# A change to a kernel

A Trainium2 kernel in Tile. Each change is traced through the code before it is run; then its result is given, and at the end why.

## The inputs

From the reference program:

~~~python
D_MODEL = 1024
BATCH = 1
SEQ = 512
DEPTH = 1
HEAD_DIM = 64
SB_HEADS = 8
DIL_PAIRS = ((128, 1), (512, 4), (2048, 16))
DIL_HEADS_PER_GROUP = 4
DIL_HEADS = DIL_HEADS_PER_GROUP * len(DIL_PAIRS)
SB_WIDTH = SB_HEADS * HEAD_DIM
DIL_WIDTH = DIL_HEADS * HEAD_DIM
DIL_OUT_WIDTH = DIL_HEADS_PER_GROUP * HEAD_DIM
IN_WIDTH = 3 * SB_WIDTH + 3 * DIL_WIDTH + 2 * D_MODEL
D_FF = ((8 * D_MODEL + 3 * 256 - 1) // (3 * 256)) * 256
Q_BLOCK = 128
RMS_EPS = 1e-6
ALIBI_MAX_BIAS = 8.0
SPLITS = tuple(int(c) for c in np.cumsum([SB_WIDTH, SB_WIDTH, SB_WIDTH, DIL_WIDTH, DIL_WIDTH, DIL_WIDTH, D_MODEL]))
kernel_name = "hybrid_stickbreak_dilated_gated"
_drawn_inputs = setup_inputs
def setup_inputs(seed: int = 0) -> dict:
    key = jax.random.key(seed)
    ks = jax.random.split(key, 11)
    f32 = jnp.float32
    def nrm(k, shape, fan_in):
        return jax.random.normal(k, shape, f32) * (fan_in ** -0.5)
    return {
        "x": jax.random.normal(ks[0], (BATCH, SEQ, D_MODEL), f32),
        "norm_mix_g": 1.0 + 0.01 * jax.random.normal(ks[1], (DEPTH, D_MODEL), f32),
        "w_in": nrm(ks[2], (DEPTH, D_MODEL, IN_WIDTH), D_MODEL),
        "w_sb_up": nrm(ks[3], (DEPTH, SB_WIDTH, D_MODEL), SB_WIDTH),
        "w_dil_up": nrm(ks[4], (DEPTH, DIL_OUT_WIDTH, D_MODEL), DIL_OUT_WIDTH),
        "w_out": nrm(ks[5], (DEPTH, D_MODEL, D_MODEL), D_MODEL),
        "norm_ffn_g": 1.0 + 0.01 * jax.random.normal(ks[6], (DEPTH, D_MODEL), f32),
        "w_ffn_in": nrm(ks[7], (DEPTH, D_MODEL, 2 * D_FF), D_MODEL),
        "w_ffn_out": nrm(ks[8], (DEPTH, D_FF, D_MODEL), D_FF),
        "norm_final_g": 1.0 + 0.01 * jax.random.normal(ks[9], (D_MODEL,), f32),
    }
def setup_inputs(seed=0):
    import zlib
    import numpy as np
    out = dict(_drawn_inputs(seed))
    spreads = {}
    factors = {'norm_mix_g': 8.0, 'norm_ffn_g': 7.821, 'norm_final_g': 5.701}
    for name, (base, spread) in spreads.items():
        noise = np.random.default_rng([zlib.crc32(name.encode()), seed]).standard_normal(out[name].shape)
        drawn = base * np.exp(spread * noise) if base else spread * noise
        out[name] = __import__('jax').numpy.asarray(drawn.astype(out[name].dtype))
    for name, factor in factors.items():
        out[name] = (out[name] * factor).astype(out[name].dtype)
    return out
~~~

## The kernel

This version passes the check below.

~~~python
import math
from contextlib import ExitStack, nullcontext
import concourse.bass as bass
import concourse.bass_isa as bass_isa
import concourse.tile as tile
from concourse import mybir
from concourse._compat import with_exitstack
from concourse.masks import make_identity
F32 = mybir.dt.float32
F32R = mybir.dt.float32r
BF16 = mybir.dt.bfloat16
AF = mybir.ActivationFunctionType
ALU = mybir.AluOpType
P = 128
S = 512
D = 1024
KD = D // P
DFF = 2816
KF = DFF // P
EPS = 1e-6
NEG = -(2.0 ** 100)
NOSYNC = mybir.DependencyInfo(mybir.DependencyClass.NoSync, mybir.DependencyReason.SCHED_ONLY)
BANKS = {"proj": 2, "att": 5, "o": 1}
RAW, NT, NR, NQ, NS = 3, 10, 9, 16, 10
@with_exitstack
def trunk_kernel(ctx, tc, xT, gains, w_in, w_up, w_o, w_f, w_d, bias, out):
    nc = tc.nc
    V, A, G, T = nc.vector, nc.scalar, nc.gpsimd, nc.tensor
    cp = ctx.enter_context(tc.tile_pool(name="cp", bufs=1))
    wp = ctx.enter_context(tc.tile_pool(name="wp", bufs=3))
    xp = ctx.enter_context(tc.tile_pool(name="xp", bufs=1))
    pp = ctx.enter_context(tc.tile_pool(name="pp", bufs=2, space=bass.MemoryType.PSUM))
    def bank(tag, name):
        return pp.tile([P, S], F32, tag=tag, name=name, bufs=BANKS[tag])
    warm = cp.tile([P, P], BF16)
    V.memset(warm, 0.0)
    pw = bank("o", "warm")
    for _ in range(9):
        T.matmul(pw, warm, warm.unsqueeze(1).to_broadcast([P, 4, P]), start=True, stop=True)
    A.preload_act_table_set("natural_log_exp_and_others")
    chunks = []
    def add_chunks(ap, n, per):
        for i in range(n):
            chunks.append((ap[i], per))
    add_chunks(w_in, 46, 1024)
    add_chunks(w_up, 8, 768)
    add_chunks(w_o, 8, 1024)
    add_chunks(w_f, 44, 1024)
    for f in range(KD):
        for o, n in ((0, 1024), (1024, 1024), (2048, 768)):
            chunks.append((w_d[f][:, o:o + n], n))
    raws, parts = {}, {}
    state = {"dma": 0, "split": 0}
    def dma_chunk(i):
        ap, n = chunks[i]
        r = wp.tile([P, 1024], F32, tag="raw", name=f"raw{i}", bufs=RAW)
        nc.sync.dma_start(out=r[:, :n], in_=ap)
        raws[i] = r
    def split_chunk(i):
        n = chunks[i][1]
        r = raws.pop(i)
        hi = wp.tile([P, 1024], F32R, tag="whi", name=f"whi{i}")
        lo = wp.tile([P, 1024], F32R, tag="wlo", name=f"wlo{i}")
        A.copy(hi[:, :n], r[:, :n])
        V.tensor_tensor(out=lo[:, :n], in0=r[:, :n], in1=hi[:, :n].bitcast(F32), op=ALU.subtract)
        parts[i] = (hi, lo)
    def weights(i, ahead=2):
        with tc.high_priority() if i > 4 else nullcontext():
            while state["split"] <= min(i + ahead, len(chunks) - 1):
                j = state["split"]
                while state["dma"] <= min(j + 2, len(chunks) - 1):
                    dma_chunk(state["dma"])
                    state["dma"] += 1
                split_chunk(j)
                state["split"] += 1
        return parts[i]
    def mm3(ps, shi, slo, mhi, mlo, first, last):
        T.matmul(ps, shi, mhi, start=first, stop=False)
        T.matmul(ps, shi, mlo, start=False, stop=False)
        T.matmul(ps, slo, mhi, start=False, stop=last)
    def split_to(hi, lo, src):
        A.copy(hi, src)
        V.tensor_tensor(out=lo, in0=src, in1=hi.bitcast(F32), op=ALU.subtract)
    xs, xh, xl = [], [], []
    sqp = ctx.enter_context(tc.tile_pool(name="sqp", bufs=2))
    gt = cp.tile([P, 24], F32)
    nc.gpsimd.dma_start(out=gt, in_=gains)
    def norm_split(k, x, gcol, hi, lo):
        g = gt[:, gcol + k:gcol + k + 1]
        i = A.mul(hi, x, g)
        V.scalar_tensor_tensor(out=lo, in0=x, scalar=g, in1=hi.bitcast(F32), op0=ALU.mult, op1=ALU.subtract)
        return i
    def norm_square(k, x, acc, name, after=None):
        sq = acc if k == 0 else sqp.tile([P, S], F32, tag="sq", name=f"sq{name}_{k}")
        i = A.activation(sq, x, AF.Square)
        if after is not None:
            tc.add_manual_dep(i.ins, after.ins.name, NOSYNC, reason="issue order")
        if k:
            G.tensor_tensor(out=acc, in0=acc, in1=sq, op=ALU.add)
    attp = tc.tile_pool(name="attp", bufs=1)
    ap_ = attp.__enter__()
    acc1 = cp.tile([P, S], F32, tag="acc", name="acc1")
    for i in range(2):
        raws[i] = wp.tile([P, 1024], F32, tag="raw", name=f"raw{i}", bufs=RAW)
        parts[i] = tuple(wp.tile([P, 1024], F32R, tag=f"w{t}", name=f"w{t}{i}") for t in ("hi", "lo"))
    state.update(dma=2, split=2)
    for k in range(KD):
        if k % 2 == 0:
            cs = slice(k * P, (k + 2) * P)
            for i in range(2):
                nc.sync.dma_start(out=raws[i][:, cs], in_=w_in[i][:, cs])
                if i == 0:
                    x = ap_.tile([P, S], F32, tag="t", name=f"x{k}", bufs=NT)
                    nc.sync.dma_start(out=x, in_=xT[k])
                    xs.append(x)
        else:
            x = ap_.tile([P, S], F32, tag="t", name=f"x{k}", bufs=NT)
            nc.sync.dma_start(out=x, in_=xT[k])
            xs.append(x)
    for k in range(KD):
        cs = slice(k * P, (k + 2) * P)
        if k % 2 == 0:
            split_to(parts[0][0][:, cs], parts[0][1][:, cs], raws[0][:, cs])
        hi = xp.tile([P, S], F32R, tag=f"xh{k}", name=f"xh{k}")
        lo = xp.tile([P, S], F32R, tag=f"xl{k}", name=f"xl{k}")
        last_split = norm_split(k, xs[k], 0, hi, lo)
        if k % 2 == 0:
            split_to(parts[1][0][:, cs], parts[1][1][:, cs], raws[1][:, cs])
        xh.append(hi)
        xl.append(lo)
    for k in range(KD):
        norm_square(k, xs[k], acc1, "1", last_split)
    ident = cp.tile([P, P], F32)
    make_identity(nc, ident)
    idb = cp.tile([P, P], BF16)
    V.tensor_copy(idb, ident)
    ones = cp.tile([P, P], F32)
    G.memset(ones, 1.0)
    mh = cp.tile([P, 8], F32)
    G.memset(mh, -0.5)
    tri0 = ap_.tile([P, S], F32, tag="t", name="tri0", bufs=NT)[:, :P]
    G.memset(tri0, -1.0)
    G.affine_select(out=tri0, in_=tri0, pattern=[[-1, P]], compare_op=ALU.is_ge, fill=0.0, base=0, channel_multiplier=1)
    tri = cp.tile([P, P], F32R)
    V.tensor_copy(tri, tri0)
    mask0 = ap_.tile([P, S], F32, tag="t", name="mask0", bufs=NT)[:, :2 * P].rearrange("p (a b) -> p a b", a=2)
    G.memset(mask0, NEG)
    G.affine_select(out=mask0, in_=mask0, pattern=[[0, 2], [-1, P]], compare_op=ALU.is_ge, fill=0.0, base=0, channel_multiplier=1)
    mask = cp.tile([P, 2, P], BF16)
    V.tensor_copy(mask, mask0)
    def blk(t, kind, c):
        if kind == 0:
            return t[:, c * P:(c + 1) * P]
        return t.rearrange("p (i c) -> p c i", c=4)[:, c, :]
    def row_factors(acc, sq, n, name):
        ps = bank("o" if name in "12" else "att", f"ss{name}")
        for t in (acc, sq):
            for j in range(n if t is not None else 0):
                T.matmul(ps[:, j:j + 1], blk(t, j // 4, j % 4), ones[:, 0:1], start=t is acc and j == 0,
                         stop=t is sq or sq is None, skip_group_check=True)
        ms = cp.tile([P, 8], F32, tag="ms", name=f"ms{name}")
        i = V.tensor_scalar(out=ms[:, :n], in0=ps[:, :n], scalar1=1.0 / D, scalar2=EPS, op0=ALU.mult, op1=ALU.add)
        r = cp.tile([P, 8], F32, tag="r", name=f"r{name}")
        G.tensor_tensor(out=r[:, :n], in0=ms[:, :n], in1=mh[:, :n], op=ALU.pow)
        return r, i
    def broadcast_rows(r, c0, n, name):
        dg = sqp.tile([P, S], F32, tag="sq", name=f"dg{name}")
        for c in range(n):
            d = dg[:, c * P:(c + 1) * P]
            if c % 2:
                A.mul(d, ident, r[:, c:c + 1])
            else:
                V.tensor_scalar_mul(d, ident, r[:, c:c + 1])
        ps = bank("o" if name in "12" else "att", f"rb{name}")
        T.matmul(ps[:, :n * P], ones, dg[:, :n * P], start=True, stop=True)
        return ps
    with tc.high_priority():
        r1, _ = row_factors(acc1, None, 8, "1")
        rbp = broadcast_rows(r1, 0, 4, "1")
        rb = cp.tile([P, S], F32, tag="rb", name="rb1")
        V.tensor_copy(rb, rbp)
    ci = [0]
    def next_weights(ahead=2):
        w = weights(ci[0], ahead)
        ci[0] += 1
        return w
    def product(ps, mh_, ml_, w, nk, first=True, last=True, k0=0):
        hi, lo = w
        for k in range(nk):
            cs = slice(k * P, (k + 1) * P)
            mm3(ps, hi[:, cs], lo[:, cs], mh_[k0 + k], ml_[k0 + k], first and k == 0, last and k == nk - 1)
    def proj_feature(name, scale=None, ps=None):
        if ps is None:
            ps = bank("proj", f"pj{name}")
            product(ps, xh, xl, next_weights(), KD)
        o = ap_.tile([P, S], F32, tag="qk", name=name, bufs=NQ)
        with tc.high_priority():
            if scale is None:
                V.tensor_tensor(out=o, in0=ps, in1=rb, op=ALU.mult)
            else:
                V.scalar_tensor_tensor(out=o, in0=ps, scalar=scale, in1=rb, op0=ALU.mult, op1=ALU.mult)
        return o
    def proj_token(name, kind, wide):
        v = ap_.tile([P, 4, wide], F32, tag=name, name=name)
        nk = 1024 // wide
        if wide == 512:
            banks = [bank("att", f"pv{name}{c}") for c in range(4)]
            order = [(j, c) for j in range(KD // nk) for c in range(4)]
            w = {}
        else:
            w = {0: next_weights(), 1: next_weights(1)}
            order = [(j, c) for c in range(4) for j in range(KD // nk)]
            banks = {}
        for j, c in order:
            if j not in w:
                w[j] = next_weights()
            if c not in banks if wide != 512 else False:
                banks[c] = bank("proj", f"pv{name}{c}")
            ps = banks[c][:, :wide]
            whi, wlo = w[j]
            for i in range(nk):
                k = j * nk + i
                cs = slice(i * wide, (i + 1) * wide)
                mm3(ps, blk(xh[k], kind, c), blk(xl[k], kind, c), whi[:, cs], wlo[:, cs], k == 0, k == KD - 1)
            if j == KD // nk - 1:
                with tc.high_priority():
                    A.mul(v[:, c, :], ps, r1[:, 4 * kind + c:4 * kind + c + 1])
        return v
    def tt(name):
        return ap_.tile([P, S], F32, tag="t", name=name, bufs=NT)
    def rt(name):
        return ap_.tile([P, S], F32R, tag="rr", name=name, bufs=NR)
    def stack(name):
        return ap_.tile([P, S], F32R, tag="st", name=name, bufs=NS)
    o_hi, o_lo = [], []
    def split_out(name, src):
        if name[0] == "s":
            hi = ap_.tile([P, S], F32R, tag=f"oh{name}", name=f"oh{name}")
            lo = ap_.tile([P, S], F32R, tag=f"ol{name}", name=f"ol{name}")
        else:
            hi, lo = stack(f"oh{name}"), stack(f"ol{name}")
        split_to(hi, lo, src)
        o_hi.append(hi)
        o_lo.append(lo)
    def sb_pair(n, q, k, v, hb):
        hs = [slice(0, 64), slice(64, 128)]
        ks, qa, qb = [], [], []
        for h in range(2):
            ks.append(stack(f"ks{n}{h}"))
            qa.append(stack(f"qa{n}{h}"))
            qb.append(stack(f"qb{n}{h}"))
            A.copy(ks[h][hs[0]], k[hs[h]])
            V.tensor_tensor(out=ks[h][hs[1]], in0=k[hs[h]], in1=ks[h][hs[0]].bitcast(F32), op=ALU.subtract)
            for r in hs:
                A.copy(qa[h][r], q[hs[h]])
                V.tensor_tensor(out=qb[h][r], in0=q[hs[h]], in1=qa[h][r].bitcast(F32), op=ALU.subtract)
        def score(ps, o, h, a, start):
            ps = ps[:, o:o + S - a * P]
            if a < 3:
                T.matmul(ps, ks[h][:, a * P:(a + 1) * P], qa[h][:, a * P:], start=start, stop=False, skip_group_check=True)
                T.matmul(ps, ks[h][:, a * P:(a + 1) * P], qb[h][:, a * P:], start=False, stop=False, skip_group_check=True)
            else:
                T.matmul(ps, k[hs[h], a * P:], q[hs[h], a * P:], start=start, stop=False, skip_group_check=True)
        def scores(name, parts, masked):
            ps = bank("att", f"z{n}{name}")
            for i, (h, a, o) in enumerate(parts):
                score(ps, o, h, a, i == 0)
            T.matmul(ps.rearrange("p (a b) -> p a b", b=P)[:, masked, :], idb, mask[:, :len(parts)], start=False, stop=False, skip_group_check=True)
            return ps
        def breaks(name, ps):
            t = tt(f"t{n}{name}")
            A.activation(t, ps, AF.Abs)
            A.activation(t, t, AF.Exp, scale=-1.0)
            A.activation(t, t, AF.Ln, bias=1.0)
            V.scalar_tensor_tensor(out=t, in0=ps, scalar=0.0, in1=t, op0=ALU.max, op1=ALU.add)
            hi, lo = rt(f"h{n}{name}"), rt(f"l{n}{name}")
            split_to(hi, lo, t)
            T.matmul(ps, tri, hi, start=False, stop=False, skip_group_check=True)
            T.matmul(ps, tri, lo, start=False, stop=True, skip_group_check=True)
            return ps, t
        def total(name, t):
            r = tt(f"r{n}{name}")
            G.partition_all_reduce(r, t, P, bass_isa.ReduceOp.add)
            return r
        def later(ps, t, cs, r):
            V.tensor_tensor(out=t[:, cs], in0=ps[:, cs], in1=r, op=ALU.subtract)
            A.activation(t[:, cs], t[:, cs], AF.Exp)
        def plain(ps, t, cols):
            v = lambda y: y.rearrange("p (a b) -> p a b", b=P)[:, cols, :]
            A.activation(v(t), v(ps), AF.Exp)
        z13 = [scores(f"x{h}", [(h, 1, 0), (h, 3, 384)], slice(0, 4, 3)) for h in range(2)]
        z2 = scores("y", [(0, 2, 0), (1, 2, 256)], slice(0, 4, 2))
        b13 = [breaks(f"x{h}", z13[h]) for h in range(2)]
        b2 = breaks("y", z2)
        r13 = [total(f"x{h}", b13[h][1]) for h in range(2)]
        r2 = total("y", b2[1])
        plain(*b2, slice(0, 4, 2))
        for h in range(2):
            o = 256 * h
            later(*b2, slice(o + 128, o + 256), r13[h][:, 384:512])
            G.tensor_tensor(out=r2[:, o + 128:o + 256], in0=r2[:, o + 128:o + 256], in1=r13[h][:, 384:512], op=ALU.add)
            plain(*b13[h], slice(0, 4, 3))
            later(*b13[h], slice(128, 384), r2[:, o:o + 256])
            G.tensor_tensor(out=r13[h][:, 128:384], in0=r13[h][:, 128:384], in1=r2[:, o:o + 256], op=ALU.add)
        z0 = [scores(f"z{h}", [(h, 0, 0)], slice(0, 1)) for h in range(2)]
        b0 = [breaks(f"z{h}", z0[h]) for h in range(2)]
        for h in range(2):
            plain(*b0[h], slice(0, 1))
            later(*b0[h], slice(128, 512), r13[h][:, 0:384])
        po = bank("o", f"o{n}")
        for a in range(4):
            for h in range(2):
                if a == 0:
                    m = b0[h][1]
                elif a == 1:
                    m = b13[h][1][:, 0:384]
                elif a == 2:
                    m = b2[1][:, 256 * h:256 * h + 256]
                else:
                    m = b13[h][1][:, 384:512]
                c = (hb + h) * 64
                T.matmul(po[hs[h], a * P:], v[:, a, c:c + 64], m, start=a == 0, stop=a == 3, skip_group_check=True)
        split_out(f"s{n}", po)
    def dil_pair(n, q, k, v):
        hs = [slice(0, 64), slice(64, 128)]
        ptiles = []
        for h in range(2):
            sl = 2 * n + h
            pr, tl = [], []
            for g in range(3):
                ps = bank("att", f"d{n}{h}{g}")
                for c in range(4):
                    T.matmul(blk(ps, g, c), blk(k[g][hs[h]], g, c), blk(q[g][hs[h]], g, c), start=True, stop=True)
                pr.append(ps)
            ps = bank("att", f"d{n}{h}3")
            for c in range(3):
                T.matmul(ps[:, (c + 1) * P:(c + 2) * P], blk(k[0][hs[h]], 0, c), blk(q[0][hs[h]], 0, c + 1), start=True, stop=True)
            pr.append(ps)
            for g in range(4):
                t = tt(f"p{n}{h}{g}")
                b = bt[:, sl, g, :]
                if g == 0:
                    vt = lambda y: y.rearrange("p (c i) -> p c i", c=4)
                    bb = b.unsqueeze(1).to_broadcast([P, 4, P])
                elif g < 3:
                    vt = lambda y: y.rearrange("p (i c) -> p i c", c=4)
                    bb = b.unsqueeze(2).to_broadcast([P, P, 4])
                else:
                    vt = lambda y: y[:, P:].rearrange("p (c i) -> p c i", c=3)
                    bb = b.unsqueeze(1).to_broadcast([P, 3, P])
                V.tensor_tensor(out=vt(t), in0=vt(pr[g]), in1=bb, op=ALU.add)
                tl.append(t)
            m = tt(f"m{n}{h}")
            V.tensor_tensor(out=m, in0=tl[0], in1=tl[1], op=ALU.max)
            V.tensor_tensor(out=m, in0=m, in1=tl[2], op=ALU.max)
            V.tensor_tensor(out=m[:, P:], in0=m[:, P:], in1=tl[3][:, P:], op=ALU.max)
            mb = tt(f"mb{n}{h}")
            G.partition_all_reduce(mb, m, P, bass_isa.ReduceOp.max)
            for g in range(4):
                s = slice(P if g == 3 else 0, S)
                V.tensor_tensor(out=tl[g][:, s], in0=tl[g][:, s], in1=mb[:, s], op=ALU.subtract)
                A.activation(tl[g][:, s], tl[g][:, s], AF.Exp)
            G.tensor_tensor(out=m, in0=tl[0], in1=tl[1], op=ALU.add)
            G.tensor_tensor(out=m, in0=m, in1=tl[2], op=ALU.add)
            G.tensor_tensor(out=m[:, P:], in0=m[:, P:], in1=tl[3][:, P:], op=ALU.add)
            ptiles.append((tl, m))
        pn = bank("o", f"n{n}")
        for g in range(3):
            for c in range(4):
                for h in range(2):
                    cl = (2 * n + h) * 64
                    T.matmul(blk(pn[hs[h]], g, c), v[g][:, c, cl:cl + 64], blk(ptiles[h][0][g], g, c),
                             start=g == 0 and c == 0, stop=False, skip_group_check=True)
        for c in range(3):
            for h in range(2):
                cl = (2 * n + h) * 64
                T.matmul(pn[hs[h], (c + 1) * P:(c + 2) * P], v[0][:, c, cl:cl + 64], ptiles[h][0][3][:, (c + 1) * P:(c + 2) * P],
                         start=False, stop=c == 2, skip_group_check=True)
        pl = bank("att", f"dl{n}")
        for h in range(2):
            T.matmul(pl[hs[h]], ones[:, :64], ptiles[h][1], start=True, stop=True)
        rl = tt(f"rl{n}")
        V.reciprocal(rl, pl)
        V.tensor_tensor(out=rl, in0=pn, in1=rl, op=ALU.mult)
        split_out(f"d{n}", rl)
    vs = None
    for n in range(4):
        first = [None, None]
        if n == 0:
            first = [bank("proj", f"first{i}") for i in range(2)]
            w = [next_weights(1 - i) for i in range(2)]
            for j in range(KD):
                for i in range(2):
                    cs = slice(j * P, (j + 1) * P)
                    mm3(first[i], w[i][0][:, cs], w[i][1][:, cs], xh[j], xl[j], j == 0, j == KD - 1)
        q = proj_feature(f"sq{n}", 0.125, first[0])
        k = proj_feature(f"sk{n}", None, first[1])
        if n == 0:
            vs = proj_token("vs", 0, 512)
        sb_pair(n, q, k, vs, 2 * n)
    bt = ap_.tile([P, 4, 512], F32, tag="vs", name="bt").rearrange("p a (b c) -> p a b c", b=4)
    nc.gpsimd.dma_start(out=bt.rearrange("p a b c -> p (a b c)"), in_=bias)
    qd, kd, vd = [], [], []
    for g in range(3):
        qd.append([proj_feature(f"dq{g}{i}", 0.125) for i in range(2)])
        kd.append([proj_feature(f"dk{g}{i}") for i in range(2)])
        if g == 0:
            vd.append(proj_token("vd0", 0, 256))
    v12 = proj_token("vd12", 1, 512)
    vd += [v12[:, :, 0:256], v12[:, :, 256:512]]
    for n in range(2):
        dil_pair(n, [t[n] for t in qd], [t[n] for t in kd], vd)
    gs, gd = [], []
    for f in range(KD):
        gs.append(proj_feature(f"gs{f}"))
        gd.append(proj_feature(f"gd{f}"))
    mhi, mlo = [], []
    for f in range(KD):
        whi, wlo = next_weights()
        p1 = bank("att", f"us{f}")
        product(p1, o_hi, o_lo, (whi, wlo), 4)
        p2 = bank("att", f"ud{f}")
        product(p2, o_hi, o_lo, (whi[:, 512:], wlo[:, 512:]), 2, k0=4)
        A.activation(gs[f], gs[f], AF.Sigmoid)
        A.activation(gd[f], gd[f], AF.Sigmoid)
        V.tensor_tensor(out=gs[f], in0=p1, in1=gs[f], op=ALU.mult)
        V.tensor_tensor(out=gd[f], in0=p2, in1=gd[f], op=ALU.mult)
        V.tensor_tensor(out=gs[f], in0=gs[f], in1=gd[f], op=ALU.add)
        hi = xp.tile([P, S], F32R, tag=f"xh{f}", name=f"mh{f}")
        lo = xp.tile([P, S], F32R, tag=f"xl{f}", name=f"ml{f}")
        split_to(hi, lo, gs[f])
        mhi.append(hi)
        mlo.append(lo)
    attp.__exit__(None, None, None)
    fp = ctx.enter_context(tc.tile_pool(name="fp", bufs=1))
    x2, uh, ul = [], [], []
    acc2 = cp.tile([P, S], F32, tag="acc", name="acc2")
    xall = fp.tile([P, KD, S], F32)
    for f in range(KD):
        x = xall[:, f, :]
        nc.gpsimd.dma_start(out=x, in_=xT[f])
        ps = bank("proj", f"po{f}")
        product(ps, mhi, mlo, next_weights(), KD)
        V.tensor_tensor(out=x, in0=ps, in1=x, op=ALU.add)
        hi = fp.tile([P, S], F32R, tag=f"uh{f}", name=f"uh{f}")
        lo = fp.tile([P, S], F32R, tag=f"ul{f}", name=f"ul{f}")
        norm_split(f, x, 8, hi, lo)
        norm_square(f, x, acc2, "2")
        x2.append(x)
        uh.append(hi)
        ul.append(lo)
    with tc.high_priority():
        r2, _ = row_factors(acc2, None, 4, "2")
        rbp2 = broadcast_rows(r2, 0, 4, "2")
        rb2 = cp.tile([P, S], F32, tag="rb", name="rb2")
        V.tensor_copy(rb2, rbp2)
    hh, hl = [], []
    for i in range(KF):
        pg = bank("att", f"pg{i}")
        product(pg, uh, ul, next_weights(), KD)
        pu = bank("att", f"pu{i}")
        product(pu, uh, ul, next_weights(), KD)
        a = fp.tile([P, S], F32, tag="fa", name=f"fa{i}", bufs=2)
        b = fp.tile([P, S], F32, tag="fb", name=f"fb{i}", bufs=2)
        V.tensor_tensor(out=a, in0=pg, in1=rb2, op=ALU.mult)
        A.activation(a, a, AF.Silu)
        V.tensor_tensor(out=b, in0=pu, in1=rb2, op=ALU.mult)
        V.tensor_tensor(out=a, in0=a, in1=b, op=ALU.mult)
        if i < KD:
            hi = xp.tile([P, S], F32R, tag=f"xh{i}", name=f"hh{i}")
            lo = xp.tile([P, S], F32R, tag=f"xl{i}", name=f"hl{i}")
        else:
            hi = fp.tile([P, S], F32R, tag=f"hh{i}", name=f"hh{i}")
            lo = fp.tile([P, S], F32R, tag=f"hl{i}", name=f"hl{i}")
        split_to(hi, lo, a)
        hh.append(hi)
        hl.append(lo)
    acc3 = cp.tile([P, S], F32, tag="acc", name="acc3")
    def finish_block(f, ps, cs):
        x = x2[f][:, cs]
        added = V.tensor_tensor(out=x, in0=ps[:, cs], in1=x, op=ALU.add)
        if f < KD - 1:
            sq = acc3 if f == 0 else sqp.tile([P, S], F32, tag="sq", name=f"sq3_{f}")
            A.activation(sq, x, AF.Square)
            if f:
                G.tensor_tensor(out=acc3, in0=acc3, in1=sq, op=ALU.add)
        else:
            A.activation(lsq[:, cs], x, AF.Square)
        A.mul(x, x, gt[:, 16 + f:17 + f])
        return added
    for f in range(KD - 1):
        ps = bank("proj", f"pd{f}")
        for j, nk in ((0, 8), (8, 8), (16, 6)):
            product(ps, hh, hl, next_weights(), nk, j == 0, j == 16, k0=j)
        finish_block(f, ps, slice(0, S))
    ws = [next_weights(2 - j) for j in range(3)]
    lsq = sqp.tile([P, S], F32, tag="sq", name="lsq")
    hs = S // 2
    def scale_rows(cs, rb3, rs3, parts, after=()):
        for i, (eng, f, n) in enumerate(parts):
            y = xall[:, f:f + n, cs]
            if eng is G:
                for j in range(n):
                    G.tensor_tensor(out=y[:, j], in0=y[:, j], in1=rs3, op=ALU.mult)
                continue
            op = V.tensor_tensor(out=y, in0=y, in1=rb3[:, :hs].unsqueeze(1).to_broadcast([P, n, hs]), op=ALU.mult)
            if after:
                tc.add_manual_dep(op.ins, after[min(i // 2, len(after) - 1)].ins.name, NOSYNC, reason="issue order")
        for _, f, n in parts:
            nc.sync.dma_start(out=out[f:f + n, :, cs].rearrange("f p t -> p f t"), in_=xall[:, f:f + n, cs])
    pending = None
    for half in range(2):
        cs = slice(half * hs, (half + 1) * hs)
        ps = bank("proj", f"pd7{half}")
        for w, j, nk in zip(ws, (0, 8, 16), (8, 8, 6)):
            product(ps[:, cs], [t[:, cs] for t in hh], [t[:, cs] for t in hl], w, nk, j == 0, j == 16, k0=j)
        added = finish_block(KD - 1, ps, cs)
        if half:
            pw = bank("proj", "warm2")
            for _ in range(4):
                T.matmul(pw, warm, warm.unsqueeze(1).to_broadcast([P, 4, P]), start=True, stop=True)
        r3, ms3 = row_factors(acc3[:, cs], lsq[:, cs], 2, f"3{half}")
        rb3 = broadcast_rows(r3, 0, 2, f"3{half}")
        rs3 = sqp.tile([P, S], F32, tag="sq", name=f"rs3{half}")[:, :hs]
        A.copy(rs3, rb3[:, :hs])
        if half:
            scale_rows(*pending, [(V, 0, 2), (V, 2, 2), (V, 4, 2), (G, 6, 2)], after=(added, ms3))
            scale_rows(cs, rb3, rs3, [(V, 0, 1), (V, 1, 2), (V, 3, 2), (G, 6, 2), (V, 5, 1)])
        pending = (cs, rb3, rs3)
def _layout(inputs, np):
    def feature(w, cols):
        k = w.shape[0] // P
        return w[:, cols].reshape(k, P, P).transpose(1, 0, 2).reshape(P, k * P)
    def token(w, wide):
        n = D * wide // (P * 1024)
        return list(w.reshape(n, D // (P * n), P, wide).transpose(0, 2, 1, 3).reshape(n, P, 1024))
    def fb(c0, i):
        return slice(c0 + i * P, c0 + (i + 1) * P)
    w = inputs["w_in"][0]
    ch = []
    for n in range(4):
        ch.append(feature(w, fb(0, n)))
        ch.append(feature(w, fb(512, n)))
        if n == 0:
            ch += token(w[:, 1024:1536], 512)
    for g in range(3):
        ch += [feature(w, fb(1536, 2 * g + i)) for i in range(2)]
        ch += [feature(w, fb(2304, 2 * g + i)) for i in range(2)]
        if g == 0:
            ch += token(w[:, 3072:3328], 256)
    ch += token(w[:, 3328:3840], 512)
    for f in range(KD):
        ch.append(feature(w, fb(3840, f)))
        ch.append(feature(w, fb(4864, f)))
    wf, wd = inputs["w_ffn_in"][0], inputs["w_ffn_out"][0]
    fch = []
    for i in range(KF):
        fch.append(feature(wf, fb(0, i)))
        fch.append(feature(wf, fb(DFF, i)))
    up = [np.concatenate([feature(inputs["w_sb_up"][0], fb(0, f)), feature(inputs["w_dil_up"][0], fb(0, f))], axis=1) for f in range(KD)]
    gains = [inputs[n].reshape(KD, P).transpose(1, 0) for n in ("norm_mix_g", "norm_ffn_g", "norm_final_g")]
    return {
        "in_xT_dram": inputs["x"][0].transpose(1, 0).reshape(KD, P, S),
        "in_gains_dram": np.concatenate(gains, axis=1),
        "in_w_in_dram": np.stack(ch),
        "in_w_up_dram": np.stack(up),
        "in_w_out_dram": np.stack([feature(inputs["w_out"][0], fb(0, f)) for f in range(KD)]),
        "in_w_ffn_in_dram": np.stack(fch),
        "in_w_ffn_out_dram": np.stack([feature(wd, fb(0, f)) for f in range(KD)]),
    }
def _alibi(np):
    slopes = np.exp2(-8.0 * np.arange(1, 13, dtype=np.float32) / np.float32(12)).astype(np.float32)
    kk, qq = np.arange(P)[:, None], np.arange(P)[None, :]
    t = np.zeros((P, 4, 4, P), np.float32)
    for h in range(4):
        same = (kk % 4) == (qq % 4)
        cases = [
            (slopes[h], qq - kk, qq >= kk, 1),
            (slopes[4 + h], qq - kk, qq >= kk, 4),
            (slopes[8 + h], qq // 4 - kk // 4, same & (qq >= kk), 16),
            (slopes[h], P + qq - kk, kk >= qq, 1),
        ]
        for g, (sl, dist, ok, dil) in enumerate(cases):
            t[:, h, g, :] = np.where(ok, -(sl * (dist * dil).astype(np.float32)), np.float32(-1e30))
    return t.reshape(P, 16 * P)
def kernel(**inputs):
    import numpy as np
    import concourse.bacc as bacc
    from concourse.bass_utils import run_bass_kernel_spmd
    inputs = {n: np.asarray(a) for n, a in inputs.items()}
    arrays = {n: np.ascontiguousarray(a) for n, a in _layout(inputs, np).items()}
    arrays["in_bias_dram"] = _alibi(np)
    nc = bacc.Bacc("TRN2", target_bir_lowering=False, num_devices=1)
    args = [nc.dram_tensor(n, a.shape, mybir.dt.from_np(a.dtype), kind="ExternalInput").ap() for n, a in arrays.items()]
    args.append(nc.dram_tensor("out_0_dram", (KD, P, S), F32, kind="ExternalOutput").ap())
    with tile.TileContext(nc, schedule_with_timeline_sim=True) as tc:
        trunk_kernel(tc, *args)
    r = run_bass_kernel_spmd(nc, [arrays], core_ids=[0])
    got = r.results[0]["out_0_dram"]
    return np.ascontiguousarray(got.reshape(D, S).transpose(1, 0)).reshape(1, S, D)
~~~

## The check

Each version is built for the chip and then run in the instruction-level simulator with its race detector on. The run must end, and the outputs must be finite and agree with the reference within bounds. A version can fail by a data race, a semaphore race, a deadlock, NaN or inf, wrong values, a read of memory that it has not written, or a refusal by the build. The simulator fills memory that was never written with NaN and refuses most reads of bytes that still belong to an earlier tile. Tile gives a tile its slot at its first write; tiles of one tag take their slots in the order in which the code first writes them, while other ready work may be reordered; a deadlock over slots is found when the kernel is built.

## Change 1, to the kernel above

~~~diff
--- before.py
+++ after.py
@@ -21,7 +21,7 @@
 NEG = -(2.0 ** 100)
 NOSYNC = mybir.DependencyInfo(mybir.DependencyClass.NoSync, mybir.DependencyReason.SCHED_ONLY)
 BANKS = {"proj": 2, "att": 5, "o": 1}
-RAW, NT, NR, NQ, NS = 3, 10, 9, 16, 10
+RAW, NT, NR, NQ, NS = 3, 12, 12, 16, 4
 @with_exitstack
 def trunk_kernel(ctx, tc, xT, gains, w_in, w_up, w_o, w_f, w_d, bias, out):
     nc = tc.nc
@@ -143,6 +143,8 @@
     G.affine_select(out=tri0, in_=tri0, pattern=[[-1, P]], compare_op=ALU.is_ge, fill=0.0, base=0, channel_multiplier=1)
     tri = cp.tile([P, P], F32R)
     V.tensor_copy(tri, tri0)
+    less = cp.tile([P, P], F32R)
+    V.tensor_scalar_mul(less, ones, -1.0)
     mask0 = ap_.tile([P, S], F32, tag="t", name="mask0", bufs=NT)[:, :2 * P].rearrange("p (a b) -> p a b", a=2)
     G.memset(mask0, NEG)
     G.affine_select(out=mask0, in_=mask0, pattern=[[0, 2], [-1, P]], compare_op=ALU.is_ge, fill=0.0, base=0, channel_multiplier=1)
@@ -244,82 +246,64 @@
         o_lo.append(lo)
     def sb_pair(n, q, k, v, hb):
         hs = [slice(0, 64), slice(64, 128)]
-        ks, qa, qb = [], [], []
-        for h in range(2):
-            ks.append(stack(f"ks{n}{h}"))
-            qa.append(stack(f"qa{n}{h}"))
-            qb.append(stack(f"qb{n}{h}"))
-            A.copy(ks[h][hs[0]], k[hs[h]])
-            V.tensor_tensor(out=ks[h][hs[1]], in0=k[hs[h]], in1=ks[h][hs[0]].bitcast(F32), op=ALU.subtract)
-            for r in hs:
-                A.copy(qa[h][r], q[hs[h]])
-                V.tensor_tensor(out=qb[h][r], in0=q[hs[h]], in1=qa[h][r].bitcast(F32), op=ALU.subtract)
-        def score(ps, o, h, a, start):
-            ps = ps[:, o:o + S - a * P]
-            if a < 3:
-                T.matmul(ps, ks[h][:, a * P:(a + 1) * P], qa[h][:, a * P:], start=start, stop=False, skip_group_check=True)
-                T.matmul(ps, ks[h][:, a * P:(a + 1) * P], qb[h][:, a * P:], start=False, stop=False, skip_group_check=True)
-            else:
-                T.matmul(ps, k[hs[h], a * P:], q[hs[h], a * P:], start=start, stop=False, skip_group_check=True)
-        def scores(name, parts, masked):
-            ps = bank("att", f"z{n}{name}")
-            for i, (h, a, o) in enumerate(parts):
-                score(ps, o, h, a, i == 0)
-            T.matmul(ps.rearrange("p (a b) -> p a b", b=P)[:, masked, :], idb, mask[:, :len(parts)], start=False, stop=False, skip_group_check=True)
-            return ps
+        def scores(name, blocks):
+            ps = [bank("att", f"z{name}{n}{h}") for h in range(2)]
+            o = 0
+            for i, a in enumerate(blocks):
+                for h in range(2):
+                    T.matmul(ps[h][:, o:o + S - a * P], k[hs[h], a * P:(a + 1) * P], q[hs[h], a * P:], start=i == 0, stop=False, skip_group_check=True)
+                o += S - a * P
+            for h in range(2):
+                cols = slice(0, 4, 3) if len(blocks) > 1 else slice(0, 1)
+                T.matmul(ps[h].rearrange("p (a b) -> p a b", b=P)[:, cols, :], idb, mask[:, :len(blocks)], start=False, stop=False, skip_group_check=True)
+            return [p[:, :o] for p in ps]
         def breaks(name, ps):
-            t = tt(f"t{n}{name}")
+            w = ps.shape[-1]
+            t = tt(f"t{n}{name}")[:, :w]
             A.activation(t, ps, AF.Abs)
             A.activation(t, t, AF.Exp, scale=-1.0)
             A.activation(t, t, AF.Ln, bias=1.0)
             V.scalar_tensor_tensor(out=t, in0=ps, scalar=0.0, in1=t, op0=ALU.max, op1=ALU.add)
-            hi, lo = rt(f"h{n}{name}"), rt(f"l{n}{name}")
+            hi, lo = rt(f"h{n}{name}")[:, :w], rt(f"l{n}{name}")[:, :w]
             split_to(hi, lo, t)
-            T.matmul(ps, tri, hi, start=False, stop=False, skip_group_check=True)
-            T.matmul(ps, tri, lo, start=False, stop=True, skip_group_check=True)
-            return ps, t
-        def total(name, t):
-            r = tt(f"r{n}{name}")
-            G.partition_all_reduce(r, t, P, bass_isa.ReduceOp.add)
-            return r
-        def later(ps, t, cs, r):
-            V.tensor_tensor(out=t[:, cs], in0=ps[:, cs], in1=r, op=ALU.subtract)
-            A.activation(t[:, cs], t[:, cs], AF.Exp)
-        def plain(ps, t, cols):
-            v = lambda y: y.rearrange("p (a b) -> p a b", b=P)[:, cols, :]
-            A.activation(v(t), v(ps), AF.Exp)
-        z13 = [scores(f"x{h}", [(h, 1, 0), (h, 3, 384)], slice(0, 4, 3)) for h in range(2)]
-        z2 = scores("y", [(0, 2, 0), (1, 2, 256)], slice(0, 4, 2))
-        b13 = [breaks(f"x{h}", z13[h]) for h in range(2)]
-        b2 = breaks("y", z2)
-        r13 = [total(f"x{h}", b13[h][1]) for h in range(2)]
-        r2 = total("y", b2[1])
-        plain(*b2, slice(0, 4, 2))
+            return t, (hi, lo)
+        def take(ps, w, parts, cs, last=False):
+            for i, t in enumerate(parts):
+                T.matmul(ps, w, t[:, cs], start=False, stop=last and i == 1, skip_group_check=True)
+        own = slice(None)
+        zx = scores("x", (1, 3))
+        zy = scores("y", (2,))
+        bx = [breaks(f"x{h}", zx[h]) for h in range(2)]
+        by = [breaks(f"y{h}", zy[h]) for h in range(2)]
         for h in range(2):
-            o = 256 * h
-            later(*b2, slice(o + 128, o + 256), r13[h][:, 384:512])
-            G.tensor_tensor(out=r2[:, o + 128:o + 256], in0=r2[:, o + 128:o + 256], in1=r13[h][:, 384:512], op=ALU.add)
-            plain(*b13[h], slice(0, 4, 3))
-            later(*b13[h], slice(128, 384), r2[:, o:o + 256])
-            G.tensor_tensor(out=r13[h][:, 128:384], in0=r13[h][:, 128:384], in1=r2[:, o:o + 256], op=ALU.add)
-        z0 = [scores(f"z{h}", [(h, 0, 0)], slice(0, 1)) for h in range(2)]
-        b0 = [breaks(f"z{h}", z0[h]) for h in range(2)]
+            take(zy[h], tri, by[h][1], own)
+            take(zy[h][:, 128:256], less, bx[h][1], slice(384, 512), True)
+            A.activation(by[h][0], zy[h], AF.Exp)
+            take(zx[h], tri, bx[h][1], own)
+            take(zx[h][:, 256:384], less, bx[h][1], slice(384, 512))
+            take(zx[h][:, 128:384], less, by[h][1], own, True)
+            A.activation(bx[h][0], zx[h], AF.Exp)
+        zz = scores("z", (0,))
+        bz = [breaks(f"z{h}", zz[h]) for h in range(2)]
         for h in range(2):
-            plain(*b0[h], slice(0, 1))
-            later(*b0[h], slice(128, 512), r13[h][:, 0:384])
+            take(zz[h], tri, bz[h][1], own)
+            take(zz[h][:, 128:512], less, bx[h][1], slice(0, 384))
+            take(zz[h][:, 256:512], less, by[h][1], own)
+            take(zz[h][:, 384:512], less, bx[h][1], slice(384, 512), True)
+            A.activation(bz[h][0], zz[h], AF.Exp)
         po = bank("o", f"o{n}")
-        for a in range(4):
+        for a in (3, 2, 1, 0):
             for h in range(2):
                 if a == 0:
-                    m = b0[h][1]
+                    m = bz[h][0]
                 elif a == 1:
-                    m = b13[h][1][:, 0:384]
+                    m = bx[h][0][:, 0:384]
                 elif a == 2:
-                    m = b2[1][:, 256 * h:256 * h + 256]
+                    m = by[h][0]
                 else:
-                    m = b13[h][1][:, 384:512]
+                    m = bx[h][0][:, 384:512]
                 c = (hb + h) * 64
-                T.matmul(po[hs[h], a * P:], v[:, a, c:c + 64], m, start=a == 0, stop=a == 3, skip_group_check=True)
+                T.matmul(po[hs[h], a * P:], v[:, a, c:c + 64], m, start=a == 3, stop=a == 0, skip_group_check=True)
         split_out(f"s{n}", po)
     def dil_pair(n, q, k, v):
         hs = [slice(0, 64), slice(64, 128)]
~~~

### Trace

1. The diff, hunk by hunk.
- Constants: tag `t` goes from 10 to 12 slots, `rr` from 9 to 12, `st` from 10 to 4, all in `attp`.
- New tile `less`, `[P, P]` F32R in `cp`, written by VectorE as `ones * -1.0`.
- `sb_pair`: the stacks `ks`, `qa`, `qb` go. `scores` runs plain fp32 matmuls on 64-partition slices of `k` and `q`, into one `att` bank per head. `breaks` narrows to `w` columns and loses its `tri` matmuls. `total`, `later`, `plain` give way to `take`, which accumulates with `tri` or `less`. The `po` loop runs a = 3, 2, 1, 0 with `start=a == 3`.

2. SBUF space. Each slot is 512 × 4 B = 2048 B per partition. The change is +2 (`t`) +3 (`rr`) −6 (`st`) = −1 slot, and `less` adds 512 B. The net is −1536 B, so the total shrinks.

3. Do 4 `st` slots suffice? The only users left are in `split_out`: `stack(f"oh{name}"), stack(f"ol{name}")` for `d0` and `d1`. That is four tiles, all live until the `ud{f}` products, in four slots.

4. Do 12 `rr` slots suffice? Per pair: `bx` takes 4, `by` 4, `bz` 4. `bx` and `by` are read by `take(zz[h]...)`, after `bz` is written, so all 12 are live at once, an exact fit. Pair n+1 takes slots freed by the `take` matmuls of pair n, which need nothing from n+1. Tag `t` holds 6 tiles per pair until the `po` matmuls, half of its 12.

5. `att` banks, 5 slots. `zx` takes two and `zy` two. `zz[0]` takes the fifth. `zz[1]` needs a release, and `zy[0]` is released after `A.activation(by[h][0], zy[h], AF.Exp)`, whose `take` matmuls stand before `scores("z", ...)` in the code. No cycle forms. At n = 0 the four `pvvs` banks are released by their `A.mul`, which does not depend on `sb_pair`.

6. Operands. `less` is written by `V.tensor_scalar_mul(less, ones, -1.0)` after `G.memset(ones, 1.0)`, before any `take`. It is F32R, matching the F32R `hi`, `lo` it multiplies. The score matmuls read partitions 0..63 for h = 0 and 64..127 for h = 1, so they are different row tiles. The Trainium skill, "PSUM — Partial Sum Buffer", states that different row tiles must not write one bank at the same time. Here `ps[h]` gives each head its own tile, which removes that hazard.

7. Written bits in `scores`. For `x`: i = 0, a = 1 writes columns 0:384 with `start=True`. i = 1, a = 3 writes 384:512 with `start=False`. The same page states that a first matmul clears the written bits over the whole 2 KiB bank on the quadrants it writes, and that a later matmul without the flag overwrites where the bit is clear and adds where it is set. The output covers 128 partitions, so 384:512 is overwritten. The mask then adds on blocks 0 and 3 (`slice(0, 4, 3)`), the two diagonals. For `y`: a = 2 writes 0:256, mask on block 0, and the returned view is `p[:, :256]`. `breaks` reads only `[:, :w]`, so columns 256:512 are never read. For `z`: a = 0 writes 0:512, mask on block 0.

8. Do the `less` terms equal the old totals? Columns map to queries as follows: `zx` 0:384 is queries 128:512 against key block 1, `zx` 384:512 is queries 384:512 against block 3, `zy` 0:256 is queries 256:512 against block 2.
- `zy[h][:, 128:256]` (queries 384:512) loses the block 3 sums `slice(384, 512)`. Width 128 on both sides.
- `zx[h][:, 256:384]` (queries 384:512) loses block 3, and `zx[h][:, 128:384]` (queries 256:512) loses the 256 columns of `by`.
- `zz[h][:, 128:512]` loses block 1 (`slice(0, 384)`), `[:, 256:512]` block 2, `[:, 384:512]` block 3.
`less.T @ t` is minus the column sum on every partition, which is what `later` subtracted. Masked entries give max(NEG, 0) + ln(1 + 0) = 0 in `t`, and Exp of about NEG gives 0. The Exp overwrites `t` only; the `take` calls read `hi` and `lo`, which stay intact. The arithmetic matches.

9. The reversed `po` loop. Could `start=a == 3` leave columns accumulating on stale bytes? Trip a = 3, h = 0 writes `po[0:64, 384:512]` and clears bits on quadrants 0 and 1 of the bank. Trip h = 1 writes partitions 64:128 and clears quadrants 2 and 3, leaving the bits of h = 0 alone. Trip a = 2 writes 256:512: 256:384 has clear bits and is overwritten, 384:512 is set and adds. Trip a = 1 overwrites 128:256 and adds on 256:512. Trip a = 0 overwrites 0:128 and adds on 128:512. The Trainium skill, "TensorE: Matmul & The Clock Gate", states that matmuls start and finish in program order. Tile's write-after-write edges keep the same-head order, since the regions overlap. All 512 columns are written before `split_out(f"s{n}", po)`. The widths of `m` are 128, 256, 384, 512, equal to `S - a * P`. Whether one matmul that mixes overwrite and add columns draws a complaint from the builder is not in the printed lines; `skip_group_check=True` is set on it.

10. Removed waits and neighbours. The GpSimd reductions and adds go, and their readers go with them. `stop=True` now falls on a sub-range matmul; the stop flag does not alter the bits. Each bank is read by ScalarE and VectorE in `breaks`, then written by `take`, then read by the Exp, all on one tile whose accesses Tile orders.

11. Precision. The scores move from split float32r products to F32 operands, the form the block 3 branch used and `dil_pair` uses. How far an fp32 matmul rounds, the Trainium skill does not say. With `norm_mix_g` scaled by 8 the scores have a spread near 64, so a relative error at fp32 level shifts exponents by about 1e-5. The column sums now use hi + lo, which reconstructs `t` closely.

12. Weighing. No certain fault turned up: space shrinks, `st` and `rr` fit exactly, and the index map agrees with the old code. The riskiest new access is the a = 2 matmul into `po[hs[h], 256:]`, partly onto unwritten columns. It is closed by `start=a == 3`, which clears the bits for the whole bank on that head's quadrants, with the simulator following those bits. The residual risks are that mixed matmul and a slot deadlock from the exact `rr` fit. The version should pass.

Verdict before the run: it passes the check (chance of passing: 77 in 100).

### Result

The version passed the check. It also gave the right result on a Trainium2 chip.

## Why change 1 passed

A near version failed with a data race:

~~~text
PsumBankConflict: PSUM bank conflict (core 0): PE WRITE(zy0_435) and the earlier PE WRITE(zy0_435) both use PSUM bank 4, partitions 0-31, and nothing orders them: the earlier instruction is PE instruction #172 and engine PE is only synchronized with PE instructions through #159. PSUM collision: two Tensor Engine matmuls from different row tiles (stationary operands at SBUF partitions 0 and 64, tiling mode 64x128) write the same PSUM bank quadrant (partitions 0-127 and 0-127) without ordering. The PE array runs different row tiles of one tiling mode concurrently; on trn2 this is NRT error 1004 (PSUM_COLLISION) at 4 or more fp32 columns per matmul and silently wrong sums at 1-2 columns.
[cut]
~~~

From that version to this one (the hunks that bear on the fault; one other is left out):

~~~diff
--- before.py
+++ after.py
@@ -247,21 +247,23 @@
     def sb_pair(n, q, k, v, hb):
         hs = [slice(0, 64), slice(64, 128)]
-        zx = [bank("att", f"zx{n}{h}") for h in range(2)]
-        zy = bank("att", f"zy{n}")
-        def place(h, a):
-            if a == 2:
-                return zy[:, 256 * h:256 * h + 256]
-            return zx[h][:, 0:384] if a == 1 else zx[h][:, 384:512]
-        def score(ps, h, a, start):
-            T.matmul(ps, k[hs[h], a * P:(a + 1) * P], q[hs[h], a * P:], start=start, stop=False, skip_group_check=True)
-        def masked(ps, blocks, m):
-            T.matmul(ps.rearrange("p (a b) -> p a b", b=P)[:, blocks, :], idb, mask[:, :m], start=False, stop=False, skip_group_check=True)
+        def scores(name, blocks):
+            ps = [bank("att", f"z{name}{n}{h}") for h in range(2)]
+            o = 0
+            for i, a in enumerate(blocks):
+                for h in range(2):
+                    T.matmul(ps[h][:, o:o + S - a * P], k[hs[h], a * P:(a + 1) * P], q[hs[h], a * P:], start=i == 0, stop=False, skip_group_check=True)
+                o += S - a * P
+            for h in range(2):
+                cols = slice(0, 4, 3) if len(blocks) > 1 else slice(0, 1)
+                T.matmul(ps[h].rearrange("p (a b) -> p a b", b=P)[:, cols, :], idb, mask[:, :len(blocks)], start=False, stop=False, skip_group_check=True)
+            return [p[:, :o] for p in ps]
         def breaks(name, ps):
-            t = tt(f"t{n}{name}")
+            w = ps.shape[-1]
+            t = tt(f"t{n}{name}")[:, :w]
             A.activation(t, ps, AF.Abs)
             A.activation(t, t, AF.Exp, scale=-1.0)
             A.activation(t, t, AF.Ln, bias=1.0)
             V.scalar_tensor_tensor(out=t, in0=ps, scalar=0.0, in1=t, op0=ALU.max, op1=ALU.add)
-            hi, lo = rt(f"h{n}{name}"), rt(f"l{n}{name}")
+            hi, lo = rt(f"h{n}{name}")[:, :w], rt(f"l{n}{name}")[:, :w]
             split_to(hi, lo, t)
             return t, (hi, lo)
@@ -269,33 +271,23 @@
             for i, t in enumerate(parts):
                 T.matmul(ps, w, t[:, cs], start=False, stop=last and i == 1, skip_group_check=True)
-        for h, a, start in ((0, 2, True), (1, 1, True), (0, 1, True), (1, 3, False), (0, 3, False), (1, 2, False)):
-            score(place(h, a), h, a, start)
+        own = slice(None)
+        zx = scores("x", (1, 3))
+        zy = scores("y", (2,))
+        bx = [breaks(f"x{h}", zx[h]) for h in range(2)]
+        by = [breaks(f"y{h}", zy[h]) for h in range(2)]
         for h in range(2):
-            masked(zx[h], slice(0, 4, 3), 2)
-        masked(zy, slice(0, 4, 2), 2)
-        bx = [breaks(f"x{h}", zx[h]) for h in range(2)]
-        by = breaks("y", zy)
-        zz = [bank("att", f"zz{n}{h}") for h in range(2)]
+            take(zy[h], tri, by[h][1], own)
+            take(zy[h][:, 128:256], less, bx[h][1], slice(384, 512), True)
+            A.activation(by[h][0], zy[h], AF.Exp)
+            take(zx[h], tri, bx[h][1], own)
+            take(zx[h][:, 256:384], less, bx[h][1], slice(384, 512))
+            take(zx[h][:, 128:384], less, by[h][1], own, True)
+            A.activation(bx[h][0], zx[h], AF.Exp)
+        zz = scores("z", (0,))
+        bz = [breaks(f"z{h}", zz[h]) for h in range(2)]
         for h in range(2):
-            score(zz[h], h, 0, True)
-        for h in range(2):
-            masked(zz[h], slice(0, 1), 1)
-        bz = [breaks(f"z{h}", zz[h]) for h in range(2)]
-        full = slice(0, S)
-        for h in range(2):
-            take(zx[h], tri, bx[h][1], full)
-        take(zy, tri, by[1], full)
-        for h in range(2):
-            o = 256 * h
-            take(zy[:, o + 128:o + 256], less, bx[h][1], slice(384, 512), h == 1)
-            take(zx[h][:, 256:384], less, bx[h][1], slice(384, 512))
-            take(zx[h][:, 128:384], less, by[1], slice(o, o + 256), True)
-        A.activation(by[0], zy, AF.Exp)
-        for h in range(2):
-            A.activation(bx[h][0], zx[h], AF.Exp)
-        for h in range(2):
-            take(zz[h], tri, bz[h][1], full)
+            take(zz[h], tri, bz[h][1], own)
             take(zz[h][:, 128:512], less, bx[h][1], slice(0, 384))
-            take(zz[h][:, 256:512], less, by[1], slice(256 * h, 256 * h + 256))
+            take(zz[h][:, 256:512], less, by[h][1], own)
             take(zz[h][:, 384:512], less, bx[h][1], slice(384, 512), True)
             A.activation(bz[h][0], zz[h], AF.Exp)
~~~

The fragile place is the new score matmul. With the stacks `ks`, `qa`, `qb` gone, its stationary operand is `k[hs[h], a * P:(a + 1) * P]`, which starts at partition 0 for head 0 and at partition 64 for head 1: two row tiles, each writing all 128 output partitions. The rule comes from the Trainium skill, "PSUM — Partial Sum Buffer": different row tiles must not write one bank at the same time. The message states it for row tiles of one tiling mode that write the same bank quadrant without ordering.

The near version took `zy = bank("att", f"zy{n}")` and placed both heads in it through `zy[:, 256 * h:256 * h + 256]`. The message names two PE writes of `zy0_435` in bank 4, with stationary operands at partitions 0 and 64. These are the `(0, 2, True)` and `(1, 2, False)` scores, the only writes into `zy` with a 64-partition stationary operand; the four scores issued between them order nothing. Disjoint columns of one bank do not help.

This version closes it with `ps = [bank("att", f"z{name}{n}{h}") for h in range(2)]`, one bank per head. The original kernel also shared the `y` bank, but its `a < 3` branch used the 128-partition `ks[h]`, not separate row tiles.

The trace in hindsight. Step 6 decided it: it named the row-tile rule and the per-head `ps[h]` that satisfies it. Step 12 ranked the mixed overwrite-and-add matmul into `po` as the riskiest access, while the near run points to the score banks. The result settles both open doubts of step 12: the mixed `po` matmul is accepted and right on the chip, and 12 `rr` slots do not deadlock. Step 11 rested on a guess about fp32 matmul rounding; the result shows the error lies within bounds.

To carry over. When a change narrows a matmul's stationary operand to slices starting at partitions 0 and 64, check that the two row tiles never write the same quadrants of one PSUM tile without ordering, even at disjoint columns. A shared bank that was safe with 128-partition operands has to be examined again.
